# A change to a kernel

A Trainium2 kernel in raw Bass. Each change is traced through the code before it is run; then its result is given, and at the end why.

## The inputs

From the reference program:

~~~python
D_MODEL = 1024
BATCH = 1
SEQ = 1024
DEPTH = 1
DEC_BATCH = 8
DEC_SEQ = 1
PAST_LEN = 2048
PAGE_SIZE = 128
H_A = 4
HD_A = 64
G_B = 4
CHUNK_B = 128
W_B = 256
H_C = 4
HD_C = 64
DILATED_PAIRS = ((128, 1), (512, 4), (2048, 16))
WINDOW_C = 2048
N_BUCKETS = 32
MAX_DIST = 2048
POOL_WINDOWS = (2, 4, 8, 16)
G_D = 4
C_D = 64
POOL_BUF = 15
N_BRANCH = 4
MIX_W = 256
Q_BLOCK = 128
D_IN = 3 * H_A * HD_A + H_A + 2 * W_B + 3 * H_C * HD_C + G_D * C_D
N_EXPERTS = 16
N_GROUPS = 4
TOP_K = 2
D_EXPERT = 256
ALPHA = (2 * DEPTH) ** 0.25
BETA = (8 * DEPTH) ** -0.25
LN_EPS = 1e-5
NEG_INF = -1e30
kernel_name = 'hybrid_fox_gmlp_dilated_pool_moe_step'
~~~

The reference program's inputs, by name, type and shape:

~~~text
x_prompt: float32 [1, 1024, 1024]
x_sample: float32 [8, 1, 1024]
cache_k_a: float32 [1, 160, 128, 4, 64]
cache_v_a: float32 [1, 160, 128, 4, 64]
cache_logf_a: float32 [1, 160, 128, 4]
state_k_c: float32 [1, 8, 2048, 4, 64]
state_v_c: float32 [1, 8, 2048, 4, 64]
state_pool_d: float32 [1, 8, 15, 256]
page_table: int32 [8, 16]
w_in: float32 [1, 1024, 2308]
b_forget: float32 [1, 4]
sgu_ln_g: float32 [1, 256]
sgu_ln_b: float32 [1, 256]
w_spatial: float32 [1, 4, 128, 128]
b_spatial: float32 [1, 4, 128]
t5_table: float32 [32, 4]
w_pool: float32 [1, 4, 64, 64]
pool_scale: float32 [1, 256]
w_gate: float32 [1, 1024, 4096]
b_gate: float32 [1, 4, 1024]
w_branch: float32 [1, 4, 256, 1024]
w_out: float32 [1, 1024, 1024]
ln1_g: float32 [1, 1024]
ln1_b: float32 [1, 1024]
w_router: float32 [1024, 16]
b_router: float32 [16]
w1: float32 [1, 16, 1024, 256]
w3: float32 [1, 16, 1024, 256]
w2: float32 [1, 16, 256, 1024]
ln2_g: float32 [1, 1024]
ln2_b: float32 [1, 1024]
~~~

## The kernel

This version passes the check below. Parts that the changes do not touch are left out, as marked.

~~~python
import math
from contextlib import ExitStack
import numpy as np
import concourse.bass as bass
from concourse import mybir
F32 = mybir.dt.float32
F32R = mybir.dt.float32r
I32 = mybir.dt.int32
U32 = mybir.dt.uint32
ALU = mybir.AluOpType
ACT = mybir.ActivationFunctionType
AX = mybir.AxisListType
P = 128
D = 1024
KD = D // P
SEQ = 1024
NT = SEQ // P
NB = 8
TOK = SEQ + NB
CH = TOK // 3
# ... lines 21 to 24 left out
W = 256
# ... lines 26 to 28 left out
ALPHA = 2.0 ** 0.25
# ... lines 30 to 35 left out
OVER = (2 * TOK - 2) // P
SLOTS = (NE + OVER) * P
TBW = SEQ + P
# ... lines 39 to 42 left out
RORDER = (8, 0, 1, 2, 3, 4, 5, 6, 7)
VFA_ORDER = (2, 3, 4, 5, 6, 7, 0, 1)
PROJECTED = ([("uv", t) for t in TILE_ORDER] + [("vfa", NT)] + [("vfa", t) for t in VFA_ORDER[:2]] + [("qka", NT)]
             + [("vfa", t) for t in VFA_ORDER[2:]]
             + [("qka", t) for t in TILE_ORDER[1:]] + [("qkc", NT), ("vpd", NT)]
             + [(c, t) for c in ("qkc", "vpd") for t in TILE_ORDER[1:]])
MERGED = (1, 3, 2, 0)
OUT_SLOT = {1: 0, 3: 1, 2: 2, 0: 3}
SC = {"qka": 0, "vfa": 512, "qkc": 772, "vpd": 1284}
SW = 1796
def rows(t):
    return P if t < NT else NB
def build(nc, a):
    ctx = ExitStack()
    with ctx:
        names = [0]
        BASE = 16512
        def at(off, shape, dt=F32):
            names[0] += 1
            return ctx.enter_context(placed(nc, f"b{names[0]}_{off}", shape, dt, BASE + off))
        sems = {}
        GOES_ON = {
            "hid": ("sc", 64), "h": ("sc_free", 64), "hs": ("ex", 64), "htr": ("pv", 16), "hT": ("evicted", 45),
            "xtr": ("proj", 45), "xh": ("pt0", 64), "xl": ("ks", 16), "w13h": ("kq", 8), "w13l": ("dv", 24),
            "w2h": ("sgd", 96), "w2l": ("wsplit", 64), "hl": ("mlo", 10), "dna": ("tb_mm", 2), "down": ("tb_src", 2), "ya": ("obT", 9), "yb": ("dT", 9),
            "selfd": ("lfg", 128), "kc": ("lfg", 160), "sinit": ("idx", 1), "self": ("wsp_m", 4), "selfs": ("tbl", 48),
            "vdma2": ("kdma0", 128), "vdma3": ("kdma1", 128), "vc0": ("lfg", 672), "vc1": ("vc1", 0),
            "plg": ("po_mm", 6), "lgT": ("oDn", 6), "sel16": ("fb", 8),
            "os": ("softplus", 2), "x2": ("v_done", 1), "vo": ("lpre", 1), "heads": ("ltot", 1),
        }
        def S(name):
            name = GOES_ON.get(name, (name, 0))[0]
            if name not in sems:
                sems[name] = ctx.enter_context(nc.semaphore(name))
            return sems[name]
        def N(name, count):
            return GOES_ON[name][1] + count
        TOKB = KD * TOK * 4
        XT, OT, MT, RING = 0, TOKB, 2 * TOKB, 3 * TOKB
        RINGB = TOKB + 8192
        QK = RING + RINGB
        VR = QK + 16384
        PD = VR + 8192
        BI = PD + 8192
        TMP = BI + 16384
        xT = at(XT, [P, KD, TOK])
        oT = at(OT, [P, 4, 2, TOK])
        mT = at(MT, [P, KD, TOK])
        w_ring = at(RING, [P, 2, KD, 512])
        uv = at(QK, [P, NT + 1, 512])
        qT = at(QK, [P, 2, SEQ])
        kT = at(QK + 8192, [P, 2, SEQ])
        va = at(VR, [P, NT, W])
        vp = at(VR, [P, NT, 512])
        fb = at(BI, [P, H, SEQ])
        tb = at(BI, [P, H, SEQ])
# ... lines 99 to 156 left out
        OB = TOKB // 4
# ... lines 158 to 164 left out
        halves = [at(PSB, [P, SEQ]), at(PSB + 4096, [P, SEQ])]
        pbuf = [halves + [at(OT + 2 * (TOKB // 4) + o, [P, SEQ]) for o in (0, 4096)],
                halves + [at(MT, [P, SEQ]), at(MT + 4096, [P, SEQ])]]
# ... lines 168 to 176 left out
        dT = at(RING, [P, 2, TOK])
        sd = at(PSB + 7168, [P, W])
        spool = at(RING + 16384, [P, 16, W])
        ps = ctx.enter_context(nc.psum_tensor("ps", [P, 8, 512], F32))
# ... lines 181 to 203 left out
        xH, xL = at(RING, [P, KD, TOK], F32R), at(XT, [P, KD, TOK], F32R)
        oH, oL = at(QK, [P, 4, 2, TOK], F32R), at(OT, [P, 4, 2, TOK], F32R)
# ... lines 206 to 210 left out
        WORDER = RORDER
# ... lines 212 to 214 left out
        wo_lo = [at(OT + OB, [P, KD, 512], F32R), at(XT, [P, KD, 512], F32R)]
        wo_hi = [at(QK, [P, KD, 512], F32R), at(XT + 16384, [P, KD, 512], F32R)]
        mL = at(MT, [P, KD, TOK], F32R)
        mring = at(QK + 16384, [P, 3, KD, P], F32R)
# ... lines 219 to 225 left out
        xin = at(OT + 3 * OB, [P, 2, D])
# ... lines 227 to 257 left out
        for nm, shape, dt in (("before", [P, P], F32), ("ones2", [P, P], F32), ("valid", [P, 9], F32), ("tileno", [P, OVER], F32),
                              ("brow", [P, 16], F32), ("first", [P, 16], F32), ("base", [P, 16], F32), ("token", [P, 9], F32)):
# ... lines 260 to 294 left out
        NQ = len(QUEUE)
        assert sorted(QUEUE) == list(range(NE + OVER))
        def emit_sp2(sp):
            def merge_weights(first, last):
                with sp.Fori(first // 2, last // 2) as i:
                    for u in range(2):
                        w0 = sp.snap(i * 2 + (1 + u), min_val=1, max_val=4 * KD)
                        src = a["w_merge"][bass.ds(i * 2 + u, 1)].rearrange("a p n -> (a p) n")
                        sp.wait_ge(S("merge_free"), w0)
                        sp.dma_start(wg[:, u, :], src).then_inc(S(f"wg{u}"), 16)
            merge_weights(0, 26)
            sp.wait_ge(S("mb"), 72)
            sp.wait_ge(S("heads"), N("heads", 2 * NB))
            for k in range(2):
                sp.dma_start(wo_raw[0][:, 4 * k:4 * k + 4, :], a["w_out"][:, 4 * k:4 * k + 4, 0:512]).then_inc(S("wo0"), 16)
            sp.dma_start(wr[:], a["w_router"]).then_inc(S("wo"), 16)
            sp.dma_start(ln1[0][:], a["ln1_g"].to_broadcast([P, D])).then_inc(S("wo"), 16)
            sp.dma_start(ln1[1][:], a["ln1_b"].to_broadcast([P, D])).then_inc(S("wo"), 16)
            merge_weights(26, 32)
            for nm in ("before", "valid", "tileno", "first", "base", "token"):
                sp.dma_start(rt[nm][:], a[nm]).then_inc(S("rc"), 16)
            sp.dma_start(rt["brow"][:], a["b_router"].to_broadcast([P, NE])).then_inc(S("rc"), 16)
# ... lines 317 to 323 stand in the diff
            for k in range(2):
                sp.dma_start(wo_raw[1][:, 4 * k:4 * k + 4, :], a["w_out"][:, 4 * k:4 * k + 4, 512:D]).then_inc(S(f"wo1_{k}"), 16)
            xs = a["xs"].rearrange("(t p) c -> t p c", p=P)
            used = {}
            def slots_of(q):
                if QUEUE[q] < NE:
                    return xs[QUEUE[q]]
                t = sp.snap(used[q] * QUEUE[q], min_val=0, max_val=NE + OVER - 1)
                return xs[bass.ds(t, 1)].rearrange("o p c -> (o p) c")
            def expert(q):
                if QUEUE[q] < NE:
                    return a["w13"][QUEUE[q]], a["w2"][QUEUE[q]]
                j = QUEUE[q] - NE
                e = sp.value_load(rt["tei"][0:1, j:j + 1], min_val=0, max_val=NE - 1)
                return (a["w13"][bass.ds(e, 1)].rearrange("a p n -> (a p) n"),
                        a["w2"][bass.ds(e, 1)].rearrange("a p n -> (a p) n"))
            def load_w13(m, src):
                half = m % 2
                sp.dma_start(w13_raw[m % 4][:].rearrange("p k n -> p (k n)"), src[:, half * 2048:(half + 1) * 2048],
                             cond=used.get(m // 2)).then_inc(S(f"w13_{m % 4}"), 16)
            def load_w2(q, src):
                sp.dma_start(w2[q % 2][:].rearrange("p k n -> p (k n)"), src, cond=used.get(q)).then_inc(S(f"w2_{q % 2}"), 16)
# ... lines 346 to 353 left out
            def store_x1(s):
                t = WORDER[s]
# ... lines 356 to 366 left out
            sp.wait_ge(S("y1"), NT + 1)
# ... lines 368 to 386 left out
            for q in range(NQ):
# ... lines 388 to 393 left out
                if q + 2 < NQ:
                    sp.wait_ge(S("w2l"), N("w2l", q + 1))
# ... lines 396 to 404 left out
            for s in range(NT + 1):
                t = WORDER[s]
                r = rows(t)
                sp.dma_start(acc[0:r, s, 0:D], a["yd"][t * P:t * P + r, :]).then_inc(S(f"yg{s}"), 16)
            for s in range(NT + 1):
                t = WORDER[s]
# ... lines 411 to 419 left out
        def emit_pe2(pe, mm, tr):
            def mm3(out, hi, lo, mhi, mlo, start, stop):
                mm(out, hi, mhi, start=start, stop=False)
                mm(out, hi, mlo, start=False, stop=False)
                return mm(out, lo, mhi, start=False, stop=stop)
# ... lines 425 to 431 left out
            def spread(n):
                pe.wait_ge(S("dmc"), n)
                mm(ps[:, 4, P:P + 32], mcol[0:32, 0:1].to_broadcast([32, P]), ident[0:32, 0:32],
                   start=True, stop=True).then_inc(S("dmb"), 1)
            def total(n):
                pe.wait_ge(S("dsum"), n)
                mm(ps[:, 4, 2 * P:2 * P + 32], one[:, 0:1].to_broadcast([P, P]), dsum[:], start=True, stop=True).then_inc(S("dtot"), 1)
            def values_of_c(b):
# ... lines 440 to 443 left out
                for r in range(4):
                    w = (b * 4 + r) * H
                    m = mm(ps[32 * r:32 * r + 32, 5 + b % 2, 0:W], pC[:, w:w + 32], vc[b % 2][:, r, :] if r < 3 else v_new[:, b % 2, :],
                           start=True, stop=True)
                m.then_inc(S("dv"), 1)
            def values_a(s):
# ... lines 450 to 455 left out
                for r in range(8 + half):
                    a_, g = half * 8 + r, r % 4
                    w = (b * 17 + a_) * H
                    m = mm(ps[32 * g:32 * g + 32, 5 + b % 2, 0:W], pA[:, w:w + 32], value_tiles[s % 4][:, r, :] if r < 8 else v_new[:, b % 2, :],
                           start=(a_ < 4), stop=(a_ >= 13))
                m.then_inc(S("dv"), 1)
            def heads_out(first, b):
# ... lines 463 to 465 left out
                for f in range(2):
                    m = mm(ps[:, 7, 384 + 2 * (NB * f + b):386 + 2 * (NB * f + b)], vo[:, f * P:(f + 1) * P], sel[:, 2 * f:2 * f + 2],
# ... lines 468 to 486 left out
            for j in range(4 * KD):
                n, ch, u = j // KD, j % KD, j % 2
                branch, slot = MERGED[n], OUT_SLOT[MERGED[n]]
                pe.wait_ge(S("wsplit"), 2 * j + 2)
                hi, lo = wH[u], wL[:, u, :]
                for c in range(3):
                    q = 3 * j + c
                    s = ((u + c) % 2) * 2
                    tk = slice(c * CH, (c + 1) * CH)
                    pe.wait_ge(S("mp"), q + 1)
                    for k in range(KD):
                        w = slice(k * P, (k + 1) * P)
                        m = mm3(ps[:, s, 0:CH], hi[:, w], lo[:, w], xH[:, k, tk], xL[:, k, tk], k == 0, k == KD - 1)
                    m.then_inc(S("mg"), 1)
                    if ch == 0 and c == 0:
                        pe.wait_ge(S("os"), N("os", (1, 2, 4, 6)[n]))
                    for f in range(2):
                        w = slice(D + f * P, D + (f + 1) * P)
                        m = mm3(ps[:, s + 1, 0:CH], hi[:, w], lo[:, w], oH[:, slot, f, tk], oL[:, branch, f, tk], f == 0, f == 1)
                    m.then_inc(S("mb"), 1)
                    decode(q)
# ... lines 508 to 529 stand in the diff
                r = rows(WORDER[s])
                pe.wait_ge(S("x1"), s + 1)
                if s == 0:
                    pe.wait_ge(S("wo"), 48)
                else:
                    pe.wait_ge(S("x1T"), s)
                for k in range(KD):
                    m = tr(ps[:, 4 + k // 4, (k % 4) * P:(k % 4) * P + r], acc[0:r, s, k * P:(k + 1) * P], r)
                m.then_inc(S("x1tr"), 1)
            def part_logits(s):
                r = rows(WORDER[s])
                pe.wait_ge(S("x1T"), s + 1)
                if s == BATCHES[2][0]:
                    pe.wait_ge(S("score"), 2)
                for k in range(KD):
                    g = k % 4
                    m = mm(ps[32 * g:32 * g + 32, part_bank(s), 384:384 + r], wr[:, k, :], x1T[:, k, 0:r],
                           start=(k < 4), stop=(k >= 4))
                m.then_inc(S("plg"), 1)
            def logits(s):
                r = rows(WORDER[s])
                pe.wait_ge(S("lgT"), N("lgT", s + 1))
                if s == 0:
                    pe.wait_ge(S("sel16"), N("sel16", 1))
                if s == BATCHES[2][0]:
                    pe.wait_ge(S("near"), 1)
                mm(ps[0:r, 6 + batch_of(s) % 2, s * NE:(s + 1) * NE], lgT[:, 0:r], sel16[:], start=True, stop=True
                   ).then_inc(S("lg"), 1)
            def positions(b):
                s0, s1 = BATCHES[b]
                pe.wait_ge(S("mask"), b + 1)
                m_ = rt["chosen"][:, s0:s1, :].rearrange("p t e -> p (t e)")
# ... lines 562 to 573 stand in the diff
                    if s == 3:
                        logits(0)
                    part_logits(s - 2)
                if s == 7:
                    pe.wait_ge(S("rc"), 112)
                    positions(0)
                y_half(s, 1)
                if s == 2:
                    part_logits(0)
                else:
                    logits(s - 2)
                x1_transposes(s - 1)
            positions(1)
            part_logits(NT - 1)
            logits(NT - 1)
            x1_transposes(NT)
            part_logits(NT)
            logits(NT)
            positions(2)
            def x_transposes(q):
                u = q % 2
# ... lines 595 to 601 left out
            def hidden(q):
# ... lines 603 to 605 left out
                for half in range(2):
# ... lines 607 to 609 left out
                    for k in range(4):
                        m = mm3(ps[:, u, :], xT_hi[u][:, 4 * half + k, :], xT_lo[u][:, 4 * half + k, :],
                                w13_hi[j][:, k, :], w13_lo[j][:, k, :], half + k == 0, half == 1 and k == 3)
                    m.then_inc(S("hid"), 1)
            def h_transposes(q):
                pe.wait_ge(S("h"), N("h", q + 1))
                if q >= 2:
                    pe.wait_ge(S("hl"), N("hl", q - 1))
# ... lines 618 to 620 left out
            def down(q):
                u = q % 2
                pe.wait_ge(S("hl"), N("hl", q + 1))
                pe.wait_ge(S("w2l"), N("w2l", q + 1))
                for c in range(2):
                    if q >= 1:
                        name = "ya" if c == 0 else "yb"
                        pe.wait_ge(S(name), N(name, q))
                    for f in range(2):
                        cs = slice(c * 512, (c + 1) * 512)
                        m = mm3(ps[:, 2 + c, :], hT_hi[:, u, f, :], hT_lo[:, u, f, :], w2_hi[u][:, f, cs], w2_lo[u][:, f, cs],
                                f == 0, f == 1)
                    m.then_inc(S("dna" if c == 0 else "down"), 1)
# ... lines 634 to 637 left out
            for q in range(NQ):
# ... lines 639 to 642 left out
                down(q)
                if q + 1 < NQ:
                    h_transposes(q + 1)
        def emit_act2(act):
# ... lines 647 to 653 left out
                        act.activation(s[:], s[:], ACT.Exp).then_inc(S("dex"), 1)
                if VALUES_C <= q < VALUES_C + NB:
                    b = q - VALUES_C
                    act.wait_ge(S("dv"), b + 1)
                    if b:
                        act.wait_ge(S("heads"), N("heads", b))
                    act.copy(vo[:], ps[:, 5 + b % 2, 0:W]).then_inc(S("vo"), 1)
                if VALUES_A <= q < VALUES_A + 2 * NB and (q - VALUES_A) % 2:
                    b = (q - VALUES_A) // 2
                    act.wait_ge(S("dv"), NB + 2 * b + 2)
                    act.wait_ge(S("heads"), N("heads", NB + b))
                    act.copy(vo[:], ps[:, 5 + b % 2, 0:W]).then_inc(S("vo"), 1)
            for q in range(12 * KD):
                if q % 6 == 0:
                    for c in range(2):
                        act.dma_start(xs0[q // 6:q // 6 + 1, c].rearrange("g p n d -> (g p) n d"), z0).then_inc(S("xs0"), 16)
                bias = wg[:, q // 3 % 2, WM:WM + 1]
                act.wait_ge(S("mp"), q + 1)
                act.wait_ge(S("mg"), q + 1)
                act.activation(sg[:, q % 2, :], ps[:, (q % 2) * 2, 0:CH], ACT.Sigmoid, bias=bias).then_inc(S("sgd"), 1)
                decode(q)
# ... lines 675 to 689 stand in the diff
                if s:
                    act.wait_ge(S("plg"), N("plg", s))
                act.copy(x1T[:, :, 0:r], ps[:, 4:6, :].rearrange("p a b -> p (a b)").rearrange("p (k r) -> p k r", r=P)[:, :, 0:r]
                         ).then_inc(S("x1T"), 1)
            def evict_logits(s):
                r = rows(WORDER[s])
                act.wait_ge(S("plg"), N("plg", s + 1))
                if s:
                    act.wait_ge(S("lg"), s)
                act.copy(lgT[:, 0:r], ps[:, part_bank(s), 384:384 + r]).then_inc(S("lgT"), 1)
            def scores(b):
                s0, s1 = BATCHES[b]
                act.wait_ge(S("lg"), s1)
                act.wait_ge(S("zeroed"), 2)
                for s in range(s0, s1):
                    r = rows(WORDER[s])
                    if r < P:
                        act.activation(rt["s"][0:r, s, :], ps[0:r, 6 + b % 2, s * NE:(s + 1) * NE], ACT.Sigmoid)
                        s0 = s + 1
                act.activation(rt["s"][:, s0:s1, :].rearrange("p t e -> p (t e)"), ps[:, 6 + b % 2, s0 * NE:s1 * NE], ACT.Sigmoid
                               ).then_inc(S("score"), 1)
            for s in range(NT + 1):
                if s == 2:
                    evict_x1T(0)
                if s >= 2:
                    evict_logits(s - 2)
# ... lines 716 to 722 stand in the diff
                if s == 7:
                    scores(1)
            def rows_left():
                act.wait_ge(S("scat"), 16 * 2 * (NT + 1))
                act.wait_ge(S("scat_far"), 16 * 2 * (NT + 1))
                act.wait_ge(S("xd"), 16 * (NT + 1))
            def w13_high(m):
                if m == 6:
                    rows_left()
                elif m >= 3:
                    act.wait_ge(S("hid"), N("hid", w13_before(m) + 1))
                act.wait_ge(S(f"w13_{m % 4}"), 16 * (m // 4 + 1))
                act.copy(w13_hi[w13_slot(m)][:].rearrange("p k n -> p (k n)"), w13_raw[m % 4][:].rearrange("p k n -> p (k n)")
                         ).then_inc(S("w13h"), 1)
            def rows_high(q):
                u = q % 2
                if q >= 2:
                    act.wait_ge(S("hid"), N("hid", 2 * (q - 1)))
                for half in range(2):
                    act.wait_ge(S("xtr"), N("xtr", 2 * q + half + 1))
                    act.copy(xT_hi[u][:, 4 * half:4 * half + 4, :].rearrange("p k r -> p (k r)"), ps[:, 4 + half, :]
# ... lines 744 to 749 left out
            def h_evict(q):
                act.wait_ge(S("htr"), N("htr", q + 1))
                if q >= 2:
                    act.wait_ge(S("down"), N("down", q - 1))
                act.copy(hT_hi[:, q % 2].rearrange("p f r -> p (f r)"), ps[:, 6 + q % 2, 0:2 * P]).then_inc(S("hT"), 1)
            def out_low(q):
                u = q % 2
                act.wait_ge(S("dna"), N("dna", q + 1))
# ... lines 758 to 762 left out
                act.activation(yo[q % 4][:, 0:512], ps[:, 2, :], ACT.Copy, scale=gt[:, q % 4, 1:2]).then_inc(S("ya"), 1)
                act.wait_ge(S("down"), N("down", q + 1))
                act.activation(yo[q % 4][:, 512:D], ps[:, 3, :], ACT.Copy, scale=gt[:, q % 4, 1:2]).then_inc(S("yb"), 1)
            def w2_high(q):
# ... lines 767 to 769 left out
                elif q >= 2:
                    act.wait_ge(S("down"), N("down", q - 1))
                act.copy(w2_hi[q % 2][:].rearrange("p k n -> p (k n)"), w2[q % 2][:].rearrange("p k n -> p (k n)")
                         ).then_inc(S("w2h"), 1)
# ... lines 774 to 799 left out
            for s in range(NT + 1):
                r = rows(WORDER[s])
# ... lines 802 to 813 left out
        def emit_dve2(dve, link, out_high, last_item):
            dve.sem_inc(S("mp"), 2)
            def split_weights(g, wait, high_done):
                dve.wait_ge(S(f"wg{g}"), wait)
                dve.tensor_copy(wH[g][:], wg[:, g, 0:WM]).then_inc(S("wsplit"), 1)
                dve.wait_ge(S("wsplit"), high_done)
                dve.tensor_tensor(wL[:, g, 0:WM], wg[:, g, 0:WM], wH[g][:].bitcast(F32), ALU.subtract
                                  ).then_inc(S("wsplit"), 1)
            def split_out_weights(k):
                raw, hi, lo = wo_raw[0][:, k, :], wo_hi[0][:, k, :], wo_lo[0][:, k, :]
                dve.wait_ge(S("wo0"), 32)
                dve.tensor_copy(hi, raw).then_inc(S("wo0h"), 1)
                dve.wait_ge(S("wo0h"), k + 1)
                dve.tensor_tensor(lo, raw, hi.bitcast(F32), ALU.subtract).then_inc(S("wo0s"), 1)
# ... lines 828 to 874 left out
            def decode_out(br, count):
                dve.wait_ge(S("heads"), N("heads", count))
                for f in range(2):
                    for hh in range(2):
                        src = ps[64 * hh:64 * hh + 64, 7, 384 + 16 * f:400 + 16 * f].rearrange("p (b h) -> p b h", h=2)[:, :, hh]
                        m = dve.tensor_copy(oT[64 * hh:64 * hh + 64, 2 * br, f, SEQ:TOK], src)
                link(m)
                new = slice(SEQ, TOK)
# ... lines 883 to 891 left out
            def decode(q):
# ... lines 893 to 908 left out
                if q in (6, 9, 12, 15):
                    split_part(3, (q - 6) // 3, slice(0, TOK))
                if q in (31, 34, 37, 40):
                    split_part(2, (q - 31) // 3, slice(0, SEQ))
                if q in (55, 58, 61, 64):
                    split_part(0, (q - 55) // 3, slice(0, SEQ))
# ... lines 915 to 918 left out
            def merge_weight(j):
                n, ch, u = j // KD, j % KD, j % 2
                for c in range(3):
                    q = 3 * j + c
                    dst = mT[:, ch, c * CH:(c + 1) * CH]
                    dve.wait_ge(S("sgd"), q + 1)
                    dve.wait_ge(S("mb"), q + 1)
                    g = sg[:, (u + c) % 2, :]
                    bp = ps[:, ((u + c) % 2) * 2 + 1, 0:CH]
                    if n == 0:
                        dve.tensor_tensor(dst, g, bp, ALU.mult).then_inc(S("mp"), 1)
                    else:
                        dve.tensor_tensor(prod[:], g, bp, ALU.mult).then_inc(S("mp"), 1)
                        dve.wait_ge(S("mp"), q + 3)
                        dve.tensor_tensor(dst, dst, prod[:], ALU.add).then_inc(S("macc"), 1)
                        dve.wait_ge(S("macc"), q - 3 * KD + 1)
                    if c == 1 and j < 4 * KD - 1:
                        split_weights((j + 1) % 2, 16 * ((j + 1) // 2 + 1), 2 * (j + 1) + 1)
                    decode(q)
                dve.sem_inc(S("merge_free"), 1)
            split_weights(0, 16, 1)
            for f in range(2):
                m = out_low(1, f, slice(0, TOK))
            m.then_inc(S("os"), 1)
            last_item()
            dve.wait_ge(S("out_vc"), 16)
            for j in range(4 * KD - 2):
                merge_weight(j)
# ... lines 947 to 955 stand in the diff
            split_out_weights(KD - 2)
            split_out_weights(KD - 1)
            first_tile(slice(0, KD - 1))
            merge_weight(4 * KD - 1)
            dve.sem_inc(S("merged"), 1)
            first_tile(slice(KD - 1, KD))
# ... lines 962 to 971 stand in the diff
            dve.tensor_reduce(sel16[:], ident[:].rearrange("p (g j) -> p j g", g=4)[:, 0:NE, :], AX.X, ALU.add).then_inc(S("sel16"), 1)
            dve.wait_ge(S("rc"), 112)
            dve.tensor_copy(acc[:, :, D + 3], rt["token"][:])
            dve.memset(rt["pre"][:, 0, :], 0.0)
            link(dve.memset(rt["s"][:], 0.0))
            dve.sem_inc(S("zeroed"), 1)
            for k in range(KD):
# ... lines 979 to 994 stand in the diff
                    m = dve.bn_stats(st12[0:r, c, :], z[:, c * 512:(c + 1) * 512])
                link(m)
                link(dve.bn_aggr(mv2[0:r, :], st12[0:r].rearrange("p c s -> p (c s)")))
                dve.tensor_scalar(rv[0:r, 0:1], mv2[0:r, 1:2], EPS, None, ALU.add).then_inc(S("var"), 1)
                dve.wait_ge(S("wo"), 48)
                link(dve.scalar_tensor_tensor(z, z, mv2[0:r, 0:1], ln1[0][0:r, :], ALU.subtract, ALU.mult))
                dve.wait_ge(S("sd"), s + 2)
                link(dve.reciprocal(rv[0:r, 0:1], rv[0:r, 1:2]))
                dve.scalar_tensor_tensor(z, z, rv[0:r, 0:1], ln1[1][0:r, :], ALU.mult, ALU.add).then_inc(S("x1"), 1)
            def ranks(v):
                link(dve.memset(cmp[:, 0:v.shape[1]], 0.0))
                for j in range(4):
                    n = v.shape[1]
                    if j < 3:
                        dve.tensor_tensor(cmp[:, 0:n, j + 1:4, j], v[:, :, j:j + 1].to_broadcast([P, n, 3 - j]),
                                          v[:, :, j + 1:4], ALU.is_ge)
                    if j > 0:
                        m = dve.tensor_tensor(cmp[:, 0:n, 0:j, j], v[:, :, j:j + 1].to_broadcast([P, n, j]),
                                              v[:, :, 0:j], ALU.is_gt)
                link(m)
            def per_expert(v, n):
# ... lines 1016 to 1018 left out
            def choose(b):
# ... lines 1020 to 1049 left out
                link(dve.tensor_scalar(R["grec"][:, sl], R["gsum"][:, sl], 1e-30, ALPHA, ALU.max, ALU.mult))
# ... lines 1051 to 1085 left out
                    link(dve.tensor_tensor(R["inc"][:, 1 - cur, d:16], R["inc"][:, cur, d:16], R["inc"][:, cur, 0:16 - d], ALU.add))
                    cur = 1 - cur
                inc = R["inc"][:, 0, :]
                link(dve.tensor_tensor(cmp16[:], per_expert(inc, OVER), per_token(R["tileno"][:], OVER), ALU.is_le))
                link(dve.tensor_reduce(R["te"][:], cmp16[:], AX.X, ALU.add))
                link(dve.tensor_scalar(R["tei"][:, 0:OVER], R["te"][:], float(NE - 1), None, ALU.min))
                link(dve.tensor_scalar(R["tei"][:, OVER:2 * OVER], R["te"][:], NE - 0.5, None, ALU.is_lt))
                dve.tensor_scalar(R["unused"][:], R["te"][:], NE - 0.5, 1e6, ALU.is_gt, ALU.mult)
                link(dve.tensor_scalar(R["first_e"][:], R["te"][:], -1.0, float(NE), ALU.mult, ALU.add))
                dve.sem_inc(S("routed"), 1)
            def far_slots():
                inc = R["inc"][:, 0, :]
                link(dve.tensor_tensor(R["so"][:], inc, R["nt"][:], ALU.subtract))
                link(dve.tensor_scalar(R["so"][:], R["so"][:], float(P), float(NE * P - P), ALU.mult, ALU.add))
                link(dve.tensor_tensor(R["tmp"][:], R["rank"][:], per_expert(R["so"][:], NT + 1), ALU.add))
                link(dve.tensor_tensor(R["tmp"][:], R["tmp"][:], R["near"][:], ALU.subtract))
                link(dve.tensor_tensor(R["tmp"][:], R["tmp"][:], R["over"][:], ALU.mult))
                link(dve.tensor_tensor(R["near"][:], R["near"][:], R["tmp"][:], ALU.add))
                link(dve.tensor_scalar(R["tmp"][:], R["over"][:], -1e6, 1e6, ALU.mult, ALU.add))
                link(dve.tensor_tensor(R["tmp"][:], R["tmp"][:], R["near"][:], ALU.add))
                pick(R["tmp"], R["slotO"], slice(0, NT + 1))
# ... lines 1107 to 1113 stand in the diff
                if s == 6:
                    place(0)
                if s == 7:
                    choose(1)
            def w13_low(m):
                dve.wait_ge(S("w13h"), N("w13h", m + 1))
                raw, lo, hi = (w[:].rearrange("p k n -> p (k n)") for w in (w13_raw[m % 4], w13_lo[w13_slot(m)], w13_hi[w13_slot(m)]))
                dve.tensor_tensor(lo, raw, hi.bitcast(F32), ALU.subtract).then_inc(S("w13l"), 1)
            def rows_low(q):
                u = q % 2
                dve.wait_ge(S(f"xg{u}"), 16 * (q // 2 + 1))
                mine = gt[:, q % 4]
                e = QUEUE[q]
                first = float(NE - e) if e < NE else rt["first_e"][:, e - NE:e - NE + 1]
                dve.tensor_scalar(rt["to"][:, q % 8:q % 8 + 1], xg[:, u, D + 3:D + 4], 0.0 if e < NE else rt["unused"][:, e - NE:e - NE + 1],
                                  4096.0, ALU.add, ALU.add)
                link(dve.tensor_scalar(mine[:, 0:1], xg[:, u, D + 2:D + 3], first, None, ALU.is_equal))
                dve.scalar_tensor_tensor(mine[:, 1:2], xg[:, u, D:D + 1], mine[:, 0:1], xg[:, u, D + 1:D + 2], ALU.mult, ALU.add)
                for half in range(2):
                    dve.wait_ge(S("xh"), N("xh", 2 * q + half + 1))
                    dve.tensor_tensor(xT_lo[u][:, 4 * half:4 * half + 4, :].rearrange("p k r -> p (k r)"),
# ... lines 1135 to 1142 left out
            def w2_low(q):
                dve.wait_ge(S("w2h"), N("w2h", q + 1))
                raw, lo, hi = (w[:].rearrange("p k n -> p (k n)") for w in (w2[q % 2], w2_lo[q % 2], w2_hi[q % 2]))
# ... lines 1146 to 1149 left out
                elif q:
                    dve.wait_ge(S("down"), N("down", q - 1))
                dve.tensor_tensor(lo, raw, hi.bitcast(F32), ALU.subtract).then_inc(S("w2l"), 1)
            def h_low(q):
                u = q % 2
                dve.wait_ge(S("hT"), N("hT", q + 1))
                dve.tensor_tensor(hT_lo[:, u].rearrange("p f r -> p (f r)"), ps[:, 6 + u, 0:2 * P],
                                  hT_hi[:, u].bitcast(F32).rearrange("p f r -> p (f r)"), ALU.subtract).then_inc(S("hl"), 1)
# ... lines 1158 to 1182 left out
            def finish(s):
                r = rows(WORDER[s])
# ... lines 1185 to 1193 left out
        def emit_pool2(pool):
            def scatter(slots, s, c, bound, sem):
                r = rows(WORDER[s])
# ... lines 1197 to 1199 left out
            for b, (s0, s1) in enumerate(BATCHES):
# ... lines 1201 to 1205 left out
            def add_rows(q):
# ... lines 1207 to 1209 left out
                pool.wait_ge(S("ya"), N("ya", q + 1))
                pool.wait_ge(S("yb"), N("yb", q + 1))
                pool.indirect_dma_start(a["yd"], bass.IndirectOffsetOnAxis(rt["to"][:, q % 8:q % 8 + 1], 0), yo[q % 4][:], None,
                                        bounds_check=TOK - 1, oob_is_err=False, compute_op=ALU.add).then_inc(S(f"ys{u}"), 16)
# ... lines 1214 to 1222 left out
        def _(sp):
# ... lines 1224 to 1231 left out
            sp.dma_start(xT[:, :, SEQ:TOK], a["xT"][:, :, SEQ:TOK]).then_inc(S("xs"), 16)
# ... lines 1233 to 1257 left out
            sp.wait_ge(S("tb_src"), 1)
# ... lines 1259 to 1307 left out
            for h in range(H):
                src = a["tb_dram"][h, P - 1:P - 1 + P * (TBW - 1)].rearrange("(p u) -> p u", u=TBW - 1)[:, 0:SEQ]
# ... lines 1310 to 1313 left out
        def _(pe):
            mm = nc.tensor.matmul
            def tr(out, in_, n=P):
                return nc.tensor.transpose(out, in_, ident[0:n, 0:n])
            def project(chunk, t):
# ... lines 1319 to 1327 left out
                for k in range(KD):
                    if t == NT:
                        for g in range(4):
                            c = slice(g * cw // 4, (g + 1) * cw // 4)
                            m = mm(ps[32 * g:32 * g + NB, j % 2, 0:cw // 4], xT[:, k, SEQ:TOK], w_ring[:, n % 2, k, c],
                                   start=(k == 0), stop=(k == KD - 1))
                    elif chunk in SPLIT:
# ... lines 1335 to 1338 left out
                        hi, lo, whi, wlo = xS[chunk != "uv"][t % 2][:, k, :], xS_low[t % 2][:, k, :], w_part(chunk, k), w_low[n % 2][:, k, :]
                        mm(ps[:, j % 2, :], hi, whi, start=(k == 0), stop=False)
                        mm(ps[:, j % 2, :], hi, wlo, start=False, stop=False)
                        m = mm(ps[:, j % 2, :], lo, whi, start=False, stop=(k == KD - 1))
                        if chunk == "qkc" and t == NT - 1 and k < KD - 1:
                            m.then_inc(S("pk"), 1)
                    else:
                        m = mm(ps[:, j % 2, 0:cw], xT[:, k, t * P:(t + 1) * P], w_ring[:, n % 2, k, 0:cw],
# ... lines 1347 to 1352 left out
            for n, (lo, hi) in enumerate(TB_PARTS):
                for h in range(H):
                    m = mm(ps[32 * h:32 * h + 32, 5 + n, 0:hi - lo], t5[:, h:h + 1].to_broadcast([NBUCK + 1, 32]), oh_rev[:, lo:hi],
                           start=True, stop=True)
            m.then_inc(S("tb_mm"), 1)
            for i in range(4):
                m = mm(ps[:, 4, i * H:(i + 1) * H], oh_dec[:, i, :], t5[:], start=True, stop=True)
            m.then_inc(S("tb_mm"), 1)
            def spatial(g):
                if g == 0:
                    pe.wait_ge(S("wsp_m"), 4)
                    pe.wait_ge(S("v_done"), 1)
                    pe.wait_ge(S("tb_src"), 1)
                elif g >= 2:
                    pe.wait_ge(S("ob"), g)
                mm(ps[:, 6 + g % 2, :].rearrange("p (t c) -> p t c", t=NT), wsp[:, g, :],
                   uv[:, 0:NT, W + 64 * g:W + 64 * g + 64], start=True, stop=True).then_inc(S("band_mm"), 1)
            def ob_transposes(*tiles):
                for t in tiles:
                    if t == 0:
                        pe.wait_ge(S("ob"), 5)
                        pe.wait_ge(S("tb_src"), 2)
                    if t >= 2:
                        pe.wait_ge(S("obT"), t - 1)
# ... lines 1377 to 1398 left out
            def qk_transposes(chunk, t, base):
# ... lines 1400 to 1403 left out
                elif chunk == "qka":
                    pe.wait_ge(S("obT"), NT + 1)
# ... lines 1406 to 1412 left out
            for i, t in enumerate(TILE_ORDER):
# ... lines 1414 to 1423 left out
            for h in range(H):
                for half in range(2):
                    if n >= 2:
                        pe.wait_ge(S("fb"), n - 1)
                    for q in range(4):
                        m = mm(ps[:, 6 + n % 2, q * P:(q + 1) * P], lf[:, half * 4 + q, h:h + 1].to_broadcast([P, P]), tri_neg[:],
# ... lines 1430 to 1432 left out
                    if n == 2:
                        mm(ps[:, 3, 0:32], ones_neg[:], lpre[:].rearrange("p t h -> p (t h)"), start=True, stop=True).then_inc(S("fb_mm"), 1)
            def attention(br, bias_ready, v_of, tail):
                pt_used = [32 * br, 16 * br]
                def scores(u):
# ... lines 1438 to 1441 left out
                    for c in range(0, L, 512):
                        e = min(L, c + 512)
                        for hh in range(2):
                            lo = 64 * hh
                            bank = 2 * hh + (c // 512 if qt >= 4 else u % 2)
                            m = mm(ps[:, bank, 0:e - c], qT[lo:lo + 64, hp, qt * P:(qt + 1) * P], kT[lo:lo + 64, hp, c:e],
# ... lines 1448 to 1450 left out
                    if br == 0:
                        for hh in range(2):
                            bank = 2 * hh + ((L - 1) // 512 if qt >= 4 else u % 2)
                            w = (L - P) % 512
                            mm(ps[:, bank, w:w + P], ident[:], causal[:], start=False, stop=True).then_inc(S("sc"), 1)
# ... lines 1456 to 1468 left out
                def values(i):
# ... lines 1470 to 1472 left out
                    for a_ in range(2):
                        for hh in range(2):
                            col = 4 * (i % 2) + 2 * a_ + hh
                            mm(ps[64 * hh:64 * hh + 64, 6, W + a_ * P:W + (a_ + 1) * P], arec[:, col:col + 1].to_broadcast([P, 64]), ident[:],
# ... lines 1477 to 1480 left out
                    for k in range(2 * j + 2):
                        lo = 0 if k <= 2 * j else P
                        for hh in range(2):
                            m = mm(ps[64 * hh:64 * hh + 64, 6, lo:2 * P], v_of(k, 2 * hp + hh), pT_of(br, hh)[:, k, lo:2 * P],
# ... lines 1485 to 1497 left out
            def bias_a():
# ... lines 1499 to 1502 left out
                mm(ps[:, 5, 0:32], trisA[:], ltot[:], start=True, stop=True).then_inc(S("lsuf"), 1)
# ... lines 1504 to 1507 left out
            for i, t in enumerate(TILE_ORDER):
# ... lines 1509 to 1513 left out
            for i, t in enumerate(TILE_ORDER):
# ... lines 1515 to 1518 left out
            for g in range(4):
# ... lines 1520 to 1523 left out
                mm(pg[:, 1:NT, :], bands[:, g, 1, :], vp[:, 1:NT, col], start=True, stop=False)
                mm(pg[:, 1:NT, :], bands[:, g, 2, :], vp[:, 0:NT - 1, col], start=False, stop=True)
                mm(pg[:, 0, :], bands[:, g, 0, :], vp[:, 0, col], start=True, stop=True).then_inc(S("band_mm"), 1)
            pe.wait_ge(S("dn"), 5)
            for t in range(NT + 1):
                if t >= 2:
                    pe.wait_ge(S("dT"), t - 1)
# ... lines 1531 to 1537 left out
            pe.wait_ge(S("dT"), NT + 1)
            for f in range(2):
                for c in range(3):
# ... lines 1541 to 1543 left out
                    mm(ps[:, n % 2, 0:CH], wpb[:, f, :], dT[:, f, c * CH:(c + 1) * CH],
# ... lines 1545 to 1549 left out
            emit_pe2(pe, mm, tr)
        @block.scalar
        def _(act):
            def evict(chunk, t):
# ... lines 1554 to 1581 left out
                elif chunk == "vfa":
                    if t == VFA_ORDER[6]:
                        act.wait_ge(S("obT"), NT + 1)
# ... lines 1585 to 1611 left out
            for i, t in enumerate(TILE_ORDER):
# ... lines 1613 to 1617 left out
            act.wait_ge(S("tb_mm"), 1)
            for n, (lo, hi) in enumerate(TB_PARTS):
                m = act.copy(tb_row[:, lo:hi], ps[:, 5 + n, 0:hi - lo])
            m.then_inc(S("tb_src"), 1)
            act.wait_ge(S("tb_mm"), 2)
            act.copy(bC[:].rearrange("p s h -> p (s h)"), ps[:, 4, 0:16]).then_inc(S("tb_src"), 1)
# ... lines 1624 to 1686 left out
            for i, t in enumerate(TILE_ORDER):
# ... lines 1688 to 1701 left out
        def _(dve):
# ... lines 1703 to 1735 left out
            for i, t in enumerate(TILE_ORDER):
# ... lines 1737 to 1765 left out
            def to_oT(n_branch, sem_in, sem_out):
                for t in range(NT + 1):
                    r = rows(t)
                    dve.wait_ge(S(sem_in), t + 1)
                    dst = oT[:, n_branch, :, t * P:t * P + r] if n_branch is not None else dT[:, :, t * P:t * P + r]
                    dve.tensor_copy(dst, ps[:, 4 + t % 2, 0:2 * P].rearrange("p (f r) -> p f r", f=2)[:, :, 0:r]
                                    ).then_inc(S(sem_out), 1)
            to_oT(1, "ob_tr", "obT")
# ... lines 1774 to 1906 left out
            for g, w in enumerate(WINDOWS):
# ... lines 1908 to 1917 left out
            to_oT(None, "d_tr", "dT")
            def out_high(n, f, cols):
                return dve.tensor_copy(oH[:, OUT_SLOT[n], f, cols], oT[:, n, f, cols])
            def side_c(u):
# ... lines 1922 to 1933 left out
                elif u == 15:
                    for f in range(2):
                        m = out_high(1, f, slice(0, TOK))
                    link(m)
            last_item = attention(1, lambda h, qt: tb[:, h, SEQ - P - P * qt:SEQ], side_c)
            emit_dve2(dve, link, out_high, last_item)
        @block.gpsimd
        def _(pool):
# ... lines 1942 to 1957 left out
            def load_keys_c(b):
# ... lines 1959 to 1961 left out
                for n, (w, d) in enumerate(DILATED):
                    pool.dma_start(kc[:, n, :], a["state_k"][b, PAST - w:PAST:d, :]).then_inc(S("kc"), 16)
            def load_values_c(b):
                if b >= 2:
                    pool.wait_ge(S("dv"), b - 1)
                for n, (w, d) in enumerate(DILATED):
# ... lines 1968 to 2047 left out
def constants():
# ... lines 2049 to 2053 left out
    for u in range(TBW):
        d = SEQ - 1 - u
# ... lines 2056 to 2060 left out
    for n, (w, s) in enumerate(DILATED):
# ... lines 2062 to 2066 left out
    for g, w in enumerate(WINDOWS):
# ... lines 2068 to 2081 left out
OUTS = {"y_p": (SEQ, D), "y_s": (NB, D), "k_a_p": (SEQ, W), "v_a_p": (SEQ, W), "lf_p": (SEQ, H), "k_a_s": (NB, W),
        "v_a_s": (NB, W), "lf_s": (NB, H), "k_c_p": (SEQ, W), "v_c_p": (SEQ, W), "k_c_s": (NB, W), "v_c_s": (NB, W),
        "pool_p": (15, W), "pd_s": (NB, W), "vb_s": (NB, W)}
SHAPES = {"y_p": (1, SEQ, D), "y_s": (NB, 1, D), "k_a_p": (1, 1, NT, P, H, HD), "v_a_p": (1, 1, NT, P, H, HD),
          "lf_p": (1, 1, NT, P, H), "k_a_s": (1, NB, 1, H, HD), "v_a_s": (1, NB, 1, H, HD), "lf_s": (1, NB, 1, H),
          "k_c_p": (1, 1, SEQ, H, HD), "v_c_p": (1, 1, SEQ, H, HD), "k_c_s": (1, NB, 1, H, HD),
          "v_c_s": (1, NB, 1, H, HD), "pool_p": (1, 1, 15, W), "pd_s": (1, NB, 1, W), "vb_s": (1, NB, 1, W)}
SCRATCH = {"s_dram": ((NB, SW), F32), "self_dram": ((2, NB * H), F32), "tb_dram": ((H, P * TBW), F32), "xs": ((SLOTS, D + 4), F32),
           "yd": ((TOK, D), F32)}
def lay_out(v):
    v = {k: np.asarray(x) for k, x in v.items()}
    x = np.concatenate([v["x_prompt"].reshape(SEQ, D), v["x_sample"].reshape(NB, D)])
# ... lines 2094 to 2127 left out
~~~

## The check

Each version is built for the chip and then run in the instruction-level simulator with its race detector on. The run must end, and the outputs must be finite and agree with the reference within bounds. A version can fail by a data race, a semaphore race, a deadlock, NaN or inf, wrong values, a read of memory that it has not written, or a refusal by the build. The simulator fills memory that was never written with NaN and refuses most reads of bytes that still belong to an earlier tile. The race detector takes semaphore waits and drains, with what follows from them, as order. Queue order serves between TensorE's matmuls and transposes, except in the row-tile case below; on another engine it does not order a compute instruction's write after an earlier compute instruction's read, whatever the distance. It also counts as data races, when nothing orders them, two engines on one PSUM bank and 32-partition quadrant, reads included; two matmuls from different row tiles of one tiling mode into one bank and quadrant; and two Pool instructions in which different Q7 cores both read or both write the same 16 partitions, the cores being counted from each operand's start partition. A wait on an engine's compute instruction covers its earlier compute instructions. Most reads of SBUF or PSUM bytes last written under another tensor's name are refused, padding included.

## Change 1, to the kernel above

~~~diff
--- before.py
+++ after.py
@@ -317,7 +317,11 @@
             def load_x(s):
                 t = WORDER[s]
                 r = rows(t)
-                sp.dma_start(xin[0:r, s % 2, :], a["x"][t * P:t * P + r, :]).then_inc(S(f"xin{s % 2}"), 16)
+                if r < P:
+                    for g in range(4):
+                        sp.dma_start(xin[32 * g:32 * g + r, s % 2, 0:W], a["x"][t * P:t * P + r, g * W:(g + 1) * W]).then_inc(S(f"xin{s % 2}"), 16)
+                else:
+                    sp.dma_start(xin[:, s % 2, :], a["x"][t * P:t * P + r, :]).then_inc(S(f"xin{s % 2}"), 16)
             load_x(0)
             load_x(1)
             sp.wait_ge(S("mb"), 96)
@@ -508,22 +512,30 @@
             def y_half(s, n):
                 t = WORDER[s]
                 r = rows(t)
-                if s >= 2:
+                if s >= 3:
                     pe.wait_ge(S("z"), s - 1)
-                pe.wait_ge(S("mlo"), s + 2 if s else 1)
-                if s == 0 and n == 0:
+                pe.wait_ge(S("mlo"), s + 1 if s >= 2 else 1)
+                if s == 1 and n == 0:
                     pe.wait_ge(S("sgd"), 95)
                 if n == 0:
                     pe.wait_ge(S("wo0s"), 8)
                 for k in range(KD):
-                    if s == 0 and n == 0 and k == KD - 1:
+                    if s == 1 and n == 0 and k == KD - 1:
                         pe.wait_ge(S("mlo"), 2)
-                    if n == 1 and s == 0:
+                    if n == 1 and s == 1:
                         pe.wait_ge(S("wo1s"), k + 1)
-                    m = mm3(ps[0:r, (s % 2) * 2 + n, :], mring[:, s % 3, k, 0:r], mL[:, k, t * P:t * P + r],
+                    m = mm3(ps[0:r, ((s + 1) % 2) * 2 + n, :], mring[:, s % 3, k, 0:r], mL[:, k, t * P:t * P + r],
                             wo_hi[n][:, k, :], wo_lo[n][:, k, :], k == 0, k == KD - 1)
                 if n == 1:
                     m.then_inc(S("y1"), 1)
+            def y_sample():
+                pe.wait_ge(S("wo1s"), KD)
+                for k in range(KD):
+                    for i, w_ in enumerate((wo_hi, wo_lo)):
+                        for g in range(4):
+                            m = mm(ps[32 * g:32 * g + NB, 4, 0:W], mT[:, k, SEQ:TOK], w_[g // 2][:, k, g % 2 * W:g % 2 * W + W].bitcast(F32),
+                                   start=(k == 0 and i == 0), stop=(k == KD - 1 and i == 1))
+                m.then_inc(S("y1"), 1)
             def batch_of(s):
                 return sum(s >= b1 for _, b1 in BATCHES)
             def x1_transposes(s):
@@ -562,12 +574,13 @@
                 w = NE * (s1 - s0)
                 mm(ps[:, 6 + b % 2, 144:144 + w], rt["before"][:], m_, start=True, stop=True)
                 mm(ps[:, 6 + b % 2, 256:256 + w], rt["ones2"][:], m_, start=True, stop=True).then_inc(S("pos"), 1)
-            y_half(0, 0)
             y_half(1, 0)
-            y_half(0, 1)
+            y_half(2, 0)
             y_half(1, 1)
+            y_sample()
             for s in range(2, NT + 1):
-                y_half(s, 0)
+                if s > 2:
+                    y_half(s, 0)
                 if s == 2:
                     x1_transposes(0)
                 else:
@@ -675,15 +688,15 @@
             def merged_high(s):
                 t = WORDER[s]
                 r = rows(t)
-                if s >= 3:
+                if s >= 4:
                     act.wait_ge(S("y1"), s - 2)
                 act.copy(mring[:, s % 3, :, 0:r], mT[:, :, t * P:t * P + r]).then_inc(S("mhi"), 1)
             act.wait_ge(S("merged"), 1)
-            merged_high(1)
+            merged_high(2)
             for k in range(KD):
                 act.wait_ge(S(f"wo1_{k // 4}"), 16)
                 act.copy(wo_hi[1][:, k, :], wo_raw[1][:, k, :]).then_inc(S("wo1h"), 1)
-            merged_high(2)
+            merged_high(3)
             def evict_x1T(s):
                 r = rows(WORDER[s])
                 act.wait_ge(S("x1tr"), s + 1)
@@ -716,7 +729,7 @@
                     evict_x1T(s - 1)
                 act.wait_ge(S("var"), s + 2)
                 act.activation(rv[:, 1:2], rv[:, 0:1], ACT.Sqrt).then_inc(S("sd"), 1)
-                if s + 3 <= NT:
+                if s and s + 3 <= NT:
                     merged_high(s + 3)
                 if s == 5:
                     scores(0)
@@ -947,9 +960,9 @@
                 if j >= 3 * KD:
                     split_out_weights(j - 3 * KD)
             def first_tile(chunks):
-                t = WORDER[0]
+                t = WORDER[1]
                 r = rows(t)
-                hi, m = mring[:, 0, chunks, 0:r], mT[:, chunks, t * P:t * P + r]
+                hi, m = mring[:, 1, chunks, 0:r], mT[:, chunks, t * P:t * P + r]
                 link(dve.tensor_copy(hi, m))
                 dve.tensor_tensor(mL[:, chunks, t * P:t * P + r], m, hi.bitcast(F32), ALU.subtract).then_inc(S("mlo"), 1)
             merge_weight(4 * KD - 2)
@@ -962,10 +975,10 @@
             def merged_low(s):
                 t = WORDER[s]
                 r = rows(t)
-                dve.wait_ge(S("mhi"), s)
+                dve.wait_ge(S("mhi"), s - 1)
                 m = mT[:, :, t * P:t * P + r]
                 dve.tensor_tensor(mL[:, :, t * P:t * P + r], m, mring[:, s % 3, :, 0:r].bitcast(F32), ALU.subtract).then_inc(S("mlo"), 1)
-            merged_low(1)
+            merged_low(2)
             dve.memset(rt["ones2"][:], 1.0)
             dve.memset(rv[:], 1.0)
             dve.memset(epsb[:], EPS / ALPHA ** 2)
@@ -979,16 +992,21 @@
                 dve.wait_ge(S("wo1h"), k + 1)
                 dve.tensor_tensor(wo_lo[1][:, k, :], wo_raw[1][:, k, :], wo_hi[1][:, k, :].bitcast(F32), ALU.subtract
                                   ).then_inc(S("wo1s"), 1)
-            merged_low(2)
+            merged_low(3)
             R = rt
             def normed(s):
                 r = rows(WORDER[s])
-                dve.wait_ge(S(f"xin{s % 2}"), 16 * (s // 2 + 1))
-                dve.wait_ge(S("y1"), s + 1)
+                dve.wait_ge(S(f"xin{s % 2}"), 16 * (s // 2 + 1) + (48 if s % 2 == 0 else 0))
+                dve.wait_ge(S("y1"), max(2, s + 1))
                 z = acc[0:r, s, 0:D]
-                for n in range(2):
-                    m = dve.scalar_tensor_tensor(z[:, n * 512:(n + 1) * 512], xin[0:r, s % 2, n * 512:(n + 1) * 512], ALPHA,
-                                                 ps[0:r, (s % 2) * 2 + n, :], ALU.mult, ALU.add)
+                if r < P:
+                    for g in range(4):
+                        m = dve.scalar_tensor_tensor(z[:, g * W:(g + 1) * W], xin[32 * g:32 * g + r, 0, 0:W], ALPHA,
+                                                     ps[32 * g:32 * g + r, 4, 0:W], ALU.mult, ALU.add)
+                else:
+                    for n in range(2):
+                        m = dve.scalar_tensor_tensor(z[:, n * 512:(n + 1) * 512], xin[0:r, s % 2, n * 512:(n + 1) * 512], ALPHA,
+                                                     ps[0:r, ((s + 1) % 2) * 2 + n, :], ALU.mult, ALU.add)
                 link(m)
                 dve.sem_inc(S("z"), 1)
                 for c in range(2):
@@ -1107,7 +1125,7 @@
                 dve.sem_inc(S("far"), 1)
             for s in range(NT + 1):
                 normed(s)
-                if s + 3 <= NT:
+                if s and s + 3 <= NT:
                     merged_low(s + 3)
                 if s == 5:
                     choose(0)
~~~

### Trace

1. Hunks in order.
   - `load_x`: for s=0 (WORDER[0]=8, r=8), four DMAs into `xin[32g:32g+8, 0, 0:256]`, semaphore `xin0`.
   - `y_half`: banks become `((s+1)%2)*2+n`; the conditions of the waits on `z`, `mlo`, `sgd`, `wo1s` shift up by one s.
   - `y_sample`: new fp32 matmuls into bank 4, increment of `y1`.
   - PE order: (1,0),(2,0),(1,1), sample, then the loop without (2,0).
   - ACT `merged_high`: starts with 2 and 3, wait on `y1` from s=4; loop skips s=0.
   - `first_tile`: now s=1, `mring` slot 1.
   - `merged_low`: `mhi` wait s-1, starts with 2 and 3; loop skips s=0.
   - `normed`: new counts on `xin`, `y1`; four reads for the sample.

2. Does `xin0` count correctly? For s=0 the four DMAs give 4*16=64; `normed(0)` waits 16*1+48=64. Tile s=2 adds 16, and the wait is 32+48=80. For s=8 it is 80+48=128, and the increments are 64+4*16=128. Odd s keeps 16*(s//2+1). The DMA guidance in the Trainium skill is that only a full count means the data landed; 64 needs all four. The line that makes the later `load_x` calls wait is left out, and its semaphore counts normed tiles, which keep their order.

3. Are the new destination partitions free? `xin` sits at OT+3*OB, bytes of branch 3 in `oT`/`oL`. Slot 0 uses bytes 0..1023 at partitions up to 103. MERGED=(1,3,2,0) reads branch 3 at n=1, q=24..47. SP has waited `mb` 72 before either load, so those PE reads are done, and the DVE split of branch 3 at q 6..15 precedes them. Closed by `sp.wait_ge(S("mb"), 72)`.

4. Which banks does the start of `y_half` meet? The last merge weight is j=31, u=1: q=93 on banks 2,3, q=94 on 0,1, q=95 on 2,3. `y_half(1,0)` writes bank 0, last read by the sigmoid of q=94, which raises `sgd` to 95: the wait is there for s==1. `y_half(2,0)` writes bank 2, read by q=95. It waits `mlo` 3: `first_tile` gives 2, `merged_low(2)` gives the third, issued after `merge_weight(31)` which waited `sgd` 96. `y_half(1,1)` writes bank 1, read by DVE at q=94; the `wo1s` wait comes after that DVE work. `y_half(2,1)` on bank 3 follows likewise.

5. Do later banks recycle safely? `y_half(3)` uses banks 0,1 of s=1 and waits `z` 2, which is `normed(1)`. `y_half(8)` uses banks 2,3 of s=6 and waits `z` 7, `normed(6)`. `normed(s)` reads `((s+1)%2)*2+n`, matching. No mismatch.

6. Is slot 1 of `mring` free when `first_tile` runs before `merge_weight(31)`? `oH` at QK has slots of 8256 bytes: slot 2 is 16512..24767, slot 3 is 24768..33023. `mring` starts at 16384 with 4096 per slot; slot 1 is 20480..24575, wholly within `oH` slot 2, which is branch 2, read at n=2. DVE has already waited `mb` past 72. Slot 2 (24576..28671) touches `oH` slot 3, still read during n=3, but ACT writes it in `merged_high(2)` only after `merged` 1, which follows `mb` 96. The suspicion does not survive the byte sums.

7. `mring` reuse: `y1` rises as y_half(1)=1, sample=2, y_half(2)=3, y_half(3)=4. `merged_high(3)` takes slot 0, unused so far in this phase. `merged_high(4)` overwrites slot 1 with `y1`≥2 (needs 1). `merged_high(5)` overwrites slot 2 with `y1`≥3, exactly y_half(2,1). `merged_high(8)` waits 6, y_half(5,1). `mhi` counts: merged_high(2)=1, so `merged_low(s)` waiting s-1 is exact. `mlo` after merged_low(s) is s+1, what `y_half(s)` waits.

8. Are the operands of `y_sample` sound? `mL` shares the bytes of `mT`, so could the sample columns carry the other name? `first_tile` and every `merged_low` from 2 to 8 write tiles 0..7 only; columns 1024..1031 stay last written as `mT` by `merge_weight`. PE waits `wo1s` 8, DVE work after all merges, so the columns are final. `wo_hi[1]` is written by ACT, and DVE waits `wo1h` before each `wo1s`, so that write is covered too. `wo_hi[0]`, `wo_lo[0]` are covered by `wo0s` 8. The bitcast keeps the tensor's own name, and both operands are fp32.

9. Bank 4: four column tiles at partitions 32g, each with K=128, so one row tile; `start` occurs once per quadrant at k=0, i=0. The PSUM page of the Trainium skill states that a first matmul clears per bank and quadrant, so the four groups are independent. Earlier readers of bank 4 on DVE in the decode work precede `wo1s`. The next writer shown is `x1_transposes(0)`, which waits `x1` 1, after the DVE reads.

10. Result values: g selects `w_[g//2]` columns g%2*256, so g covers output columns g*256..g*256+255, matching `z[:, g*W:(g+1)*W]`. hi plus lo times full `mT` gives the product. Each `scalar_tensor_tensor` has one SBUF tensor and one PSUM tensor, both starting at 32g, and output at partition 0; the two-SBUF-input quadrant hazard does not arise.

11. Is there a cycle? `normed(0)` and `normed(1)` wait `y1` 2; PE reaches the sample after `mlo` 3 and `wo1s` 8, which DVE and ACT give before their loops. At s=2 PE waits `x1` 1, then does y_half(2,1), raising `y1` to 3. ACT at s=1 does `merged_high(4)` with `y1`≥2; DVE `merged_low(4)` after `normed(1)` waits `mhi` 3. At s=8 PE needs `mlo` 9 from merged_low(8), after `normed(5)`, which needs y_half(5). The total of `y1` is 8+1=9, what SP waits.

12. Weighing: the riskiest accesses are the write of `mring` slot 1 before the last merge, closed by the byte sum in step 6, and bank 4, closed by `pe.wait_ge(S("wo1s"), KD)`. Small remaining doubt lies in the left-out `load_x` loop and in other users of bank 4. The forecast is that the version passes.

Verdict before the run: it passes the check (chance of passing: 88 in 100).

### Result

The version deadlocked.

~~~text
DeadlockException: Deadlock detected!
simulate(): machine quiescent with 7 timeline(s) still parked — deadlock:
  Core 0: ACT waits for PE, PE waits for DVE, DVE waits for ACT.
  The program has branches, so an instruction said to be still to come may never run.
  Core 0: ACT is stuck at I-10947 (EventSemaphore, just before kernel.py:776): tb_mm (Sem185) is 2 and must be >= 3. PE I-8014 (Matmult, kernel.py:428) would add 1, but comes 6 instructions after I-8008, where PE is stuck; 31 more instructions would add to it.
  Core 0: PE is stuck at I-8008 (EventSemaphore, just before kernel.py:426): mlo (Sem227) is 10 and must be >= 11. DVE I-14087 (TensorTensor, kernel.py:1174) would add 1, but DVE is stuck at it; 30 more instructions would add to it.
  Core 0: DVE is stuck at I-14087 (TensorTensor, kernel.py:1174): evicted (Sem115) is 46 and must be >= 47. ACT I-10952 (TensorCopy, kernel.py:767) would add 1, but comes 3 instructions after I-10947, where ACT is stuck; 30 more instructions would add to it.
  Core 0: PL is stuck at I-15178 (EventSemaphore, just before kernel.py:1230): obT (Sem189) is 9 and must be >= 10. ACT I-10948 (Activation, kernel.py:776) would add 1, but comes 1 instruction after I-10947, where ACT is stuck; 31 more instructions would add to it.
  Core 0: SP is stuck at I-525 (DMACopy, kernel.py:357): ks (Sem166) is 22 and must be >= 24. DVE I-14099 (TensorTensor, kernel.py:1152) would add 1, but comes 7 instructions after I-14087, where DVE is stuck; 57 more instructions would add to it.
~~~

## Trying a fix

PE's line says `mlo` is 10 and must be at least 11. `GOES_ON` lets `hl` continue on `mlo` from 10: the old total was two `first_tile` calls plus `merged_low(1)` to `merged_low(8)`. The change dropped one low split, by starting with `merged_low(2)` and skipping the call at s=0, so the total is 2+7=9. `h_low(0)` raises it to 10, while `down(0)` waits `N("hl", 1)`, which is 11. ACT waits for the product's `tb_mm` 3, so it does not reach the next `h_evict`; DVE waits for that eviction as `evicted` 47, and the circle closes. The repair must lower the base to 9. That corrects every `hl` wait through `N`; an extra increment would only mimic a split that no longer exists. `y1` still totals 9, and `mhi`, now 7, has no entry in `GOES_ON`.

~~~diff
--- before.py
+++ after.py
@@ -65,5 +65,5 @@
             "hid": ("sc", 64), "h": ("sc_free", 64), "hs": ("ex", 64), "htr": ("pv", 16), "hT": ("evicted", 45),
             "xtr": ("proj", 45), "xh": ("pt0", 64), "xl": ("ks", 16), "w13h": ("kq", 8), "w13l": ("dv", 24),
-            "w2h": ("sgd", 96), "w2l": ("wsplit", 64), "hl": ("mlo", 10), "dna": ("tb_mm", 2), "down": ("tb_src", 2), "ya": ("obT", 9), "yb": ("dT", 9),
+            "w2h": ("sgd", 96), "w2l": ("wsplit", 64), "hl": ("mlo", 9), "dna": ("tb_mm", 2), "down": ("tb_src", 2), "ya": ("obT", 9), "yb": ("dT", 9),
             "selfd": ("lfg", 128), "kc": ("lfg", 160), "sinit": ("idx", 1), "self": ("wsp_m", 4), "selfs": ("tbl", 48),
             "vdma2": ("kdma0", 128), "vdma3": ("kdma1", 128), "vc0": ("lfg", 672), "vc1": ("vc1", 0),
~~~

With base 9, `down(0)` waits `mlo` 10, which `h_low(0)` gives, and each later `hl` wait again needs exactly its own split. The merged-tile waits reach at most 9, so they are untouched. The patch adds no access and no increment. The remaining risk is a fault that the deadlock hid, in the expert phase or the final values, or a left-out line that counts `mlo` or `mhi` by hand; the earlier phases already ran without a report. Chance of passing: 91 in 100.

The patched version passed the check.

The pass confirms that the base was the whole of what stopped this version: the waits on `hl` again match their splits. The patched version was not run on a chip. The patch cures the fault, adds no wait and no increment, and gives up no overlap and no part of the change. The printed lines show no other place to mend.

## Why change 1 failed

The rule that decides the case is in the code: `N` adds the base in `GOES_ON` to the count, so for a wait to count exactly its own phase's increments, the base must equal the final count of the phase before it. A base above that count asks for an increment too many, and a base below it lets the wait pass early, which is safe only where something else gives the order. Before the change the base was exactly that total, and this equality protected `down` and `h_transposes`. A chip would hang too, since its semaphore counts the same increments; no chip run is shown.

The trace in hindsight. No step visited `GOES_ON`. Step 7 wrote "`mlo` after merged_low(s) is s+1, what `y_half(s)` waits", and step 11 wrote "At s=8 PE needs `mlo` 9 from merged_low(8)". Both counts are right, so the new total was already there. Step 11 searched for a cycle only as far as the end of the `y_half` phase, with `y1` at 9, and did not follow `mlo` beyond it.

The printed `"hl": ("mlo", 10)`, read beside `pe.wait_ge(S("hl"), N("hl", q + 1))` in `down`, would have shown the mismatch with that total.

Step 12 forecast a pass, which the run refuted, and put the remaining doubt on `load_x` and bank 4. The patched version passed with both as the change left them.

To carry over. When a change removes or adds increments of a semaphore, take its new final count and compare it with every alias that continues on it, here the bases in `GOES_ON`, not only with the waits under its own name.
